# A change to a kernel

A Trainium2 kernel in raw Bass. Each change is traced through the code before it is run; then its result is given, and at the end why.

## The inputs

From the reference program:

~~~python
D_MODEL = 1024
BATCH = 1
SEQ = 512
DEPTH = 1
N_META = 16
GRID_W = 64
Q_BLOCK = 128
HEAD_DIM = 64
ROPE_THETA = 10000.0
EPS = 1e-6
A_HEADS = 8
A_KV_HEADS = 2
A_GROUP = A_HEADS // A_KV_HEADS
A_WIDTH = A_HEADS * HEAD_DIM
A_KV_WIDTH = A_KV_HEADS * HEAD_DIM
B_HEADS = 4
B_VDIM = 2 * HEAD_DIM
B_WIDTH = B_HEADS * B_VDIM
MIX_WIDTH = A_WIDTH + B_WIDTH
IN_WIDTH = A_WIDTH + 2 * A_KV_WIDTH + 3 * B_WIDTH
D_FF = -(-8 * D_MODEL // (3 * 256)) * 256
MLA_HEADS = 8
MLA_Q_RANK = 384
MLA_KV_RANK = 256
MLA_NOPE_DIM = 64
MLA_ROPE_DIM = 32
MLA_V_DIM = 64
MLA_QK_DIM = MLA_NOPE_DIM + MLA_ROPE_DIM
FOX_HEADS = 8
FOX_HEAD_DIM = 64
FOX_WIDTH = FOX_HEADS * FOX_HEAD_DIM
MIX_WIDTH_2 = MLA_HEADS * MLA_V_DIM + FOX_WIDTH
BLOCK_Q = 128
IN_SPLITS = (MLA_Q_RANK, MLA_KV_RANK, MLA_ROPE_DIM, FOX_WIDTH, FOX_WIDTH, FOX_WIDTH, FOX_HEADS)
IN_WIDTH_2 = sum(IN_SPLITS)
PEER_HEADS = 8
N_KEYS = 128
N_EXPERTS = N_KEYS * N_KEYS
PEER_QDIM = 256
PEER_HALF = PEER_QDIM // 2
def setup_inputs(seed=0):
    out = dict(first_inputs(seed))
    for name, value in second_inputs(seed + 1).items():
        if name != "x":
            out[name + "_2"] = value
    return out
def setup_inputs(seed=0):
    import zlib
    import numpy as np
    out = dict(_drawn_inputs(seed))
    spreads = {}
    factors = {'a_q_norm_g': 8.0,
     'a_k_norm_g': 8.0,
     'b_lambda_k1': 8.0,
     'b_lambda_q2': 8.0,
     'b_ada_2': 7.54,
     'norm1_g_2': 8.0,
     'mla_qa_g_2': 8.0,
     'mla_kva_g_2': 8.0,
     'w_uq_2': 2.899,
     'mla_q_g_2': 8.0,
     'mla_k_g_2': 8.0,
     'fox_q_g_2': 8.0,
     'fox_k_g_2': 8.0,
     'norm2_g_2': 8.0}
    for name, (base, spread) in spreads.items():
        noise = np.random.default_rng([zlib.crc32(name.encode()), seed]).standard_normal(out[name].shape)
        drawn = base * np.exp(spread * noise) if base else spread * noise
        out[name] = __import__('jax').numpy.asarray(drawn.astype(out[name].dtype))
    for name, factor in factors.items():
        out[name] = (out[name] * factor).astype(out[name].dtype)
    return out
~~~

## The kernel

This version passes the check below. Parts that the changes do not touch are left out, as marked.

~~~python
from contextlib import ExitStack
import numpy as np
import concourse.bass as bass
from concourse import mybir
ALU = mybir.AluOpType
ACT = mybir.ActivationFunctionType
F32 = mybir.dt.float32
F32R = mybir.dt.float32r
I32 = mybir.dt.int32
U32 = mybir.dt.uint32
AX = mybir.AxisListType
P = 128
D = 1024
KD = D // P
T = 4
META = 16
KEYS = T * P + META
HALF = KEYS // 2
FF = 2816
NF = FF // P
EPS = 1e-6
HD = 64
SCALE = HD ** -0.5
LAM_INIT = 0.2
MLA_QK = 96
MLA_SCALE = MLA_QK ** -0.5
QR, KVR = 384, 256
LAT = 680
HEADS2 = 16
PH, TOPK, NKEYS = 8, 16, 128
SLOTS = PH * TOPK
DT = T - 1
DN = DT * P
# ... lines 34 to 41 stand in the diff
UR, VR, GB, RW = 3, 3, 4, 3
NCAND = 16 + 15 * 8
FIRST_ROW, LAST_ROW = 4, NE - AHEAD
LOW = -3.0e38
MASK = -(2.0 ** 100)
CH = 2048
W_IN, W_OUT = 0, 9
W_GU = W_OUT + 4
W_DOWN = W_GU + NF
W_IN2 = W_DOWN + NF // 2
W_LAT = W_IN2 + 9
W_O2 = W_LAT + 3
W_PQ = W_O2 + 4
NCHUNK = W_PQ + 8
WR = 6
C_G1, C_GF, C_N1, C_N2, C_BADA, C_QA, C_KVA, NCOL = 0, 8, 16, 24, 32, 80, 83, 85
K_ID, K_TRIU, K_MASK, K_ONES, K_IOTA, K_FREQ, NCONST = 0, 128, 256, 384, 512, 528, 544
RA_ROPE, RA_SUB, RA_LAM, NRA = 0, 512, 640, 896
RB_C, RB_MQ, RB_MK, RB_FQ, RB_FK, RB_BF, NRB = 0, 1024, 1120, 1216, 1280, 1344, 1352
TWO_PI = 2.0 * np.pi
# ... lines 62 to 66 left out
def build(nc, wst, wada, x_in, meta_in, cols_in, rowsa_in, rowsb_in, rope_in, const_in, pos_in,
          subk_in, peer_u, peer_v, out):
    ctx = ExitStack()
    with ctx:
        def sb(name, shape, dt=F32):
            return ctx.enter_context(nc.sbuf_tensor(name, shape, dt))
        def sem(name):
            return ctx.enter_context(nc.semaphore(name))
        def cut(arena, at, *dims):
            n = int(np.prod(dims))
            v = arena[:, at:at + n]
# ... lines 78 to 86 left out
        ps = ctx.enter_context(nc.psum_tensor("ps", [P, 8, 512], F32))
# ... lines 88 to 90 left out
        r2 = sb("r2", [P, 17312])
# ... lines 92 to 171 left out
        qktok = [[cut(r2, at, 8, MLA_QK), cut(r2, at + 768, 8, MLA_QK)] for at in (12960, 14496)]
# ... lines 173 to 198 left out
        keys = cut(r1, 10720, NKEYS)
# ... lines 200 to 215 left out
        gst = cut(r2, 16960, 2, T * PH)
        stage = [cut(big, NKEYS * HT * b, NKEYS, HT) for b in range(2)]
        one = [[cut(r1, CHUNK * P * (2 * b + a), CHUNK, P) for a in range(2)] for b in range(4)]
        slotT = [gates[:, 0, 0:384], gates[:, 0, 384:768], r1[:, 10240:10624]]
        xback = [cut(big, 8192 + D * i, D) for i in range(T)]
        hot = cut(r2, 0, 2, SLOTS, TOPK)
# ... lines 222 to 225 left out
        picks = [v.rearrange("p (a s) -> p a s", a=2) for v in (gates[:, 0, 768:1024], r1[:, 10848:11104], rowsb[:, 0:256])]
        gring = cut(big, 0, 2, 2 * DT, GB * HT)
# ... lines 228 to 247 left out
        u_by_key, v_by_key = (w.rearrange("(a b) d -> a b d", b=NKEYS) for w in (peer_u, peer_v))
        xd = nc.dram_tensor("xd", (T, P, D), F32).ap()
        gd = nc.dram_tensor("gd", (2 * DT, P, NKEYS * HT), F32).ap()
# ... lines 251 to 279 left out
        la_rms, la_n, la_tr, la_T, la_acc, la_ev = (
            sem(n) for n in ("la_rms", "la_n", "la_tr", "la_T", "la_acc", "la_ev"))
        mq_red, mq_rms, mq_tok, mq_tr, mq_ev = (sem(n) for n in ("mq_red", "mq_rms", "mq_tok", "mq_tr", "mq_ev"))
        s2_ready, max2, exp2, pt2, pt2_done, av2, o2_done = (
            sem(n) for n in ("s2_ready", "max2", "exp2", "pt2", "pt2_done", "av2", "o2_done"))
        h2_tr, h2_ev, qp_acc, qp_ev, sk_acc, sk_ev = (
            sem(n) for n in ("h2_tr", "h2_ev", "qp_acc", "qp_ev", "sk_acc", "sk_ev"))
        hd_ready, top_done, gate_exp, picks_ready, slot_tr, slot_ready = (
            sem(n) for n in ("hd_ready", "top_done", "gate_exp", "picks_ready", "slot_tr", "slot_ready"))
        one_ready, g_acc, g_ev = (sem(n) for n in ("one_ready", "g_acc", "g_ev"))
        g_out = [[sem(f"g_out{b}{q}") for q in range(4)] for b in range(2)]
        g_in = [sem(f"g_in{i}") for i in range(2)]
        u_load = [sem(f"u_load{i}") for i in range(UR)]
        v_load = [sem(f"v_load{i}") for i in range(VR)]
        keys_acc, u_tr, u_hi_done, u_lo_done, v_hi_done, v_lo_done = (
            sem(n) for n in ("keys_acc", "u_tr", "u_hi_done", "u_lo_done", "v_hi_done", "v_lo_done"))
        a_acc, a_ready, w_done, ew_hi_done, ew_lo_done, v_acc = (
            sem(n) for n in ("a_acc", "a_ready", "w_done", "ew_hi_done", "ew_lo_done", "v_acc"))
        u_in = [sem(f"u_in{i}") for i in range(RW)]
        v_in = [sem(f"v_in{i}") for i in range(RW)]
# ... lines 300 to 306 stand in the diff
        ln_base = [0, 5, 9, 13]
        def chunk(eng, c):
            eng.wait_ge(w_load[c % WR], 16 * (c // WR + 1))
        def high_of(c):
            if c < W_GU:
                return (mid_hi if c < W_OUT + 2 else w2_hi)[:, (c - W_OUT) % 2, :]
            if c < W_LAT:
                return (w_hi if c < W_IN2 else w2_hi)[:, (c - W_GU) % 2, :]
            return (w2_hi if c < W_O2 + 2 else o2_hi)[:, (c - W_O2) % 2, :]
        def split_no(c):
            return c - W_OUT + 1 - (W_O2 - W_LAT if c >= W_O2 else 0)
        def passes(w_parts, h_parts):
            (whi, wlo), (hhi, hlo) = w_parts, h_parts
            return ((whi, hhi), (wlo, hhi), (whi, hlo))
        gate_at = (NF - 5, NF - 3)
        def rows_of(t):
            return P if t < T else META
        pv_jobs = []
        for t in range(T):
            for h in range(8):
                pv_jobs.append((t, 16 * t + h, 1, h))
            for h in range(4):
                pv_jobs.append((t, 16 * t + 8 + 2 * h, 2, h))
# ... lines 330 to 332 left out
        for d in range(SLOTS):
            rows3.append((0, d))
            if d >= 24:
                rows3.append((1, d - 24))
        rows3 += [(1, n) for n in range(SLOTS - 24, SLOTS)]
        def row_step(n):
            return FIRST_ROW + n * (LAST_ROW - FIRST_ROW) // len(rows3)
        def rows_at(i):
            return [n for n in range(len(rows3)) if row_step(n) == i]
        dots_step = [row_step(rows3.index((0, 16 * h + 15))) for h in range(PH)]
        head_step = [max(3 * h, row_step(rows3.index((0, 16 * h))) - 10) for h in range(PH)]
        def tops_at(i):
            return [(h, part) for h in range(PH) for part in range(3) if i == head_step[h] + part]
        def stage_free(eng, n):
            if n >= 2:
                for q in range(4):
                    eng.wait_ge(g_out[n % 2][q], 16 * (n // 2))
        def gates_out(eng, q):
            for b in range(2):
                eng.wait_ge(g_out[b][q], 16 * DT)
        def in_bank(s):
            return 3 if s % 2 and s < 2 * AHEAD else 1
        def acc_bank(j):
# ... lines 356 to 362 stand in the diff
        block = ctx.enter_context(nc.Block())
        @block.sync
        def _(sp):
            for t in range(T):
                sp.dma_start(x[:, t, :], x_in[t]).then_inc(x_in_s[t], 16)
            for c in range(WR):
                sp.dma_start(ring[:, c, :], wst[c]).then_inc(w_load[c], 16)
            whole = (NCHUNK - WR) // WR
            with sp.Fori(0, whole) as i:
                for c in range(WR):
                    sp.wait_ge(w_used, i * WR + (c + 1))
                    sp.dma_start(ring[:, c, :], wst[bass.ds(i * WR + (WR + c), 1), :, :].rearrange("a p n -> p (a n)")
                                 ).then_inc(w_load[c], 16)
            for c in range(WR * (whole + 1), NCHUNK):
                sp.wait_ge(w_used, c - WR + 1)
                sp.dma_start(ring[:, c % WR, :], wst[c]).then_inc(w_load[c % WR], 16)
            def load_u(j):
                if j >= UR:
                    sp.wait_ge(u_tr, 2 * (j - UR) + 2)
                sp.dma_start(uraw[:, j % UR, :], u_by_key[:, j, :]).then_inc(u_load[j % UR], 16)
# ... lines 383 to 401 left out
            sp.wait_ge(g_acc, DT * NCH)
# ... lines 403 to 423 left out
            sp.dma_start(out[DT], xback[DT]).then_inc(y_out, 16)
            for t in range(DT):
# ... lines 426 to 429 left out
        def _(pool):
            pool.memset(qz, 0.0).then_inc(setup_pool, 1)
            def split(c):
# ... lines 433 to 435 left out
                pool.tensor_tensor(w_lo[:, c % WR, :], ring[:, c % WR, :], high_of(c).bitcast(F32),
                                   ALU.subtract).then_inc(w_lo_done, 1)
# ... lines 438 to 441 left out
            split(W_OUT + 2)
            split(W_OUT + 3)
            pool.wait_ge(mixt_ev, T)
            for m in range(48):
                if m == 4:
                    pool.wait_ge(out_acc, 4 * T)
                    pool.dma_start(crow, rowsb_in[:, RB_C:RB_C + D].broadcast_to([P, D])).then_inc(crow_in_s, 16)
                if m >= 4:
                    pool.wait_ge(ada_used, m - 3)
                pool.dma_start(adar[:, m % 4, :], wada[m]).then_inc(ada_load[m % 4], 16)
            pool.wait_ge(gate_ev, 2)
            pool.wait_ge(ln_tr, 13)
            pool.memset(ftok, 0.0)
            pool.drain()
            pool.memset(ftok[:, 0:2, :, HD:HD + 1], 1.0)
            pool.memset(ftok[:, 2:4, :, HD + 1:HD + 2], 1.0)
            pool.drain().then_inc(setup_pool, 1)
            pool.wait_ge(exp2, HEADS2 * (T - 1) + 8)
            split(W_O2)
# ... lines 461 to 475 stand in the diff
                rows, got, done, table = ((urows, u_in, u_row, peer_u), (vrows, v_in, v_row, peer_v))[kind]
                if kind == 0 and n % TOPK == 0:
                    pool.wait_ge(idx_ready, n // TOPK + 1)
                if n >= RW:
                    pool.wait_ge(done, n - RW + 1)
                pool.indirect_dma_start(rows[n % RW], None, table, bass.IndirectOffsetOnAxis(ap=idx[:, n:n + 1], axis=0)
                                        ).then_inc(got[n % RW], 16)
        @block.scalar
        def _(act):
            act.dma_start(const[:], const_in).then_inc(const_in_s, 16)
            act.dma_start(cols[:], cols_in).then_inc(const_in_s, 16)
            act.dma_start(xmeta[0:META, :], meta_in).then_inc(x_in_s[4], 16)
            act.dma_start(ropec, rope_in).then_inc(rope_in_s, 16)
            act.dma_start(ropeg, rowsa_in[:, 0:512].broadcast_to([P, 512])).then_inc(rope_in_s, 16)
            act.dma_start(rowsa[:], rowsa_in[:, 512:NRA].broadcast_to([P, NRA - 512])).then_inc(rope_in_s, 16)
            act.dma_start(rowsb[:], rowsb_in[:, D:NRB].broadcast_to([P, NRB - D])).then_inc(rowsb_in_s, 16)
            act.dma_start(pos[:], pos_in).then_inc(rowsb_in_s, 16)
            def norm(layer, tiles, junk):
                for t in tiles:
# ... lines 495 to 518 left out
            def pj_evac(j):
# ... lines 520 to 525 left out
                if n in (0, 1, 3, 4):
                    h = 4 * n if n < 2 else 8 + 4 * (n - 3)
                    act.activation(qz[0:64, h:h + 4:2, s:s + P], b[0:64], ACT.Copy)
                    act.activation(qz[64:P, h + 1:h + 4:2, s:s + P], b[64:P], ACT.Copy).then_inc(pj_ev, 1)
                elif n == 2:
                    act.activation(kTa[:, :, s:s + r], b[:, :, 0:r], ACT.Copy).then_inc(pj_ev, 1)
                else:
                    act.activation(kTb[:, 2 * (n - 5):2 * (n - 5) + 2, s:s + r], b[:, :, 0:r],
                                   ACT.Copy).then_inc(pj_ev, 1)
            for j, (n, t) in enumerate(pj_jobs):
# ... lines 536 to 538 left out
                if n < 7:
# ... lines 540 to 545 left out
                    if n == 2:
                        act.activation(va[0:r, t, :], b[:, P:256], ACT.Copy)
                    act.activation(raw[0:r, j % 3, 0:w], b[:, 0:w], ACT.Copy)
                else:
                    act.activation(vb[0:r, t, (n - 7) * 256:(n - 6) * 256], b, ACT.Copy)
# ... lines 551 to 557 left out
            def high_part(c):
# ... lines 559 to 561 left out
                act.activation(high_of(c), ring[:, c % WR, :], ACT.Copy).then_inc(w_hi_done, 1)
# ... lines 563 to 570 left out
            def prob_evac(p):
# ... lines 572 to 574 left out
                act.activation(probT[:, p % 2, 0:512], ps[:, 4 + p % 2, :], ACT.Copy).then_inc(pta_done, 1)
# ... lines 576 to 586 left out
            def mix_and_norm(first, layer, junk):
                for t in range(T + 1):
                    if t < T:
                        act.wait_ge(mixt_tr, first + t + 1)
                        act.activation(h_hi[:, :, t * P:(t + 1) * P],
                                       ps[:, 0:2, :].rearrange("p a (b n) -> p (a b) n", n=P),
                                       ACT.Copy).then_inc(mixt_ev, 1)
# ... lines 594 to 600 left out
            def high_act(g):
                if g >= 2:
                    act.wait_ge(w_used, W_DOWN + g - 1)
                act.activation(a_hi[:, g % 2], aT[:, 2 * g:2 * g + 2, :], ACT.Copy).then_inc(a_hi_done, 1)
# ... lines 605 to 608 left out
            for f in range(NF):
# ... lines 610 to 616 left out
                for g in range(2):
                    if f == gate_at[g] + 1:
                        act.wait_ge(gate_acc, g + 1)
                        act.activation(gates[:, g, :].rearrange("p (a b) -> p a b", a=2),
                                       ps[:, 4 + 2 * g:6 + 2 * g, :], ACT.Copy).then_inc(gate_ev, 1)
# ... lines 622 to 632 left out
            def fx_evac(k):
# ... lines 634 to 637 left out
                act.activation(dst[:, h:h + 4, t * P:(t + 1) * P],
                               ps[:, k % 4, :].rearrange("p (a n) -> p a n", a=4), ACT.Copy).then_inc(fx_ev, 1)
            def latent_squares(t):
                for i, (at, n) in enumerate(((0, QR), (QR, KVR))):
                    act.drain()
                    act.activation(lat_junk[:, 0:n], lat[:, t, at:at + n], ACT.Square, scale=n ** -0.5, bias=zero[:],
# ... lines 644 to 647 left out
            for j in range(9 * T):
# ... lines 649 to 654 left out
                if n < 3:
                    first = 256 * ((n + 2) % 3)
                    w = min(256, LAT - first)
                    act.activation(lat[:, t, first:first + w], b[:, 0:w], ACT.Copy)
                elif n < 7:
# ... lines 660 to 664 left out
                    act.activation(fraw[:, k % 2, :], b, ACT.Copy)
                else:
                    act.activation(v_fox[:, t, 256 * (n - 7):256 * (n - 6)], b, ACT.Copy)
# ... lines 668 to 683 left out
            act.activation(pair_r[:, 0, :], ident, ACT.Copy)
            act.activation(pair_r[:, 1, :], maskt, ACT.Copy)
            def latent_evac(t):
                for g in range(4):
                    dst = qT_mla if g < 2 else kT_mla
                    act.wait_ge(mq_tr, 4 * t + g + 1)
                    act.activation(dst[0:MLA_QK, 4 * (g % 2):4 * (g % 2) + 4, t * P:(t + 1) * P],
                                   ps[0:MLA_QK, 6 + g % 2, :].rearrange("p (a n) -> p a n", a=4),
                                   ACT.Copy).then_inc(mq_ev, 1)
            for t in range(T):
# ... lines 694 to 703 left out
                act.activation(qtok, ps[:, 2:4, 0:384].rearrange("p a (b n) -> p a b n", n=MLA_QK), ACT.Copy)
                kv = ps[:, 4:6, :].rearrange("p a (b n) -> p (a b) n", n=P)
                act.activation(ktok[:, :, 0:64], kv[:, :, 0:64], ACT.Copy)
                act.activation(v_mla[:, t, :].rearrange("p (h n) -> p h n", h=8), kv[:, :, 64:P], ACT.Copy)
                act.activation(ktok[:, :, 64:96], each(lat[:, t, 640:672], 8), ACT.Copy)
# ... lines 709 to 718 left out
            for i in range(T * HEADS2 + 1):
# ... lines 720 to 728 left out
                if i >= 1:
# ... lines 730 to 734 left out
                    act.activation(probT2[:, u % 2, 0:n], ps[:, 2 + u % 2, 0:n], ACT.Copy).then_inc(pt2_done, 1)
            mix_and_norm(T, 3, xn4)
            act.wait_ge(h2_tr, 1)
            act.activation(h2.rearrange("p (a b) -> p a b", a=2), ps[:, 4:6, :], ACT.Copy).then_inc(h2_ev, 1)
            def u_high(s):
# ... lines 740 to 742 left out
                act.activation(uT_hi[:, s % 2], ps[:, in_bank(s), :].rearrange("p (k n) -> p k n", k=KD // 2), ACT.Copy
                               ).then_inc(u_hi_done, 1)
            def v_high(i):
# ... lines 746 to 748 left out
                act.activation(v_hi[:, i % 2, :], vraw[:, i % VR, :], ACT.Copy).then_inc(v_hi_done, 1)
            def w_high(i):
# ... lines 751 to 753 left out
                act.activation(ew_hi[:, i % 2, :], w_of[:, i % 2, :], ACT.Copy).then_inc(ew_hi_done, 1)
# ... lines 755 to 760 left out
            def u_rest(s):
# ... lines 762 to 764 left out
                act.activation(uT_lo[:, s % 2], ps[:, in_bank(s), :].rearrange("p (k n) -> p k n", k=KD // 2), ACT.Copy
                               ).then_inc(u_lo_done, 1)
            for c in range(17):
                if c < 16:
                    act.wait_ge(qp_acc, c + 1)
                    if c >= 4:
                        act.wait_ge(sk_acc, c - 3)
                    act.activation(qpT[:, c % 4, :], ps[:, c % 4, :], ACT.Copy).then_inc(qp_ev, 1)
                if c >= 1:
                    act.wait_ge(sk_acc, c)
                    act.activation(scf[:, :, (c - 1) * P:c * P],
                                   ps[:, 4 + (c - 1) % 4, :].rearrange("p (t n) -> p t n", t=T),
                                   ACT.Copy).then_inc(sk_ev, 1)
            def slots_evac(t):
                act.wait_ge(slot_tr, t + 1)
                act.activation(slotT[t], ps[:, 2, 0:384], ACT.Copy).then_inc(slot_ready, 1)
            def half_evac(s):
                if s + 1 < 2 * AHEAD:
                    u_rest(s + 1)
                if s % 2 and s < 2 * AHEAD - 1:
                    gelu(s // 2)
                if s + 2 <= 2 * AHEAD:
                    u_high(s + 2)
            def gate_exps(t):
                act.wait_ge(top_done, 8 * DT - DT + t + 1)
                act.activation(gate[:, t, :], gate[:, t, :], ACT.Exp, bias=zero[:]).then_inc(gate_exp, 1)
            act.wait_ge(qp_acc, 16)
            act.activation(minus, ident, ACT.Copy, scale=-1.0).then_inc(minus_ready, 1)
            act.wait_ge(x_out, 16 * T)
            u_high(0)
            u_high(1)
# ... lines 796 to 805 stand in the diff
                    h, at = n * CHUNK // HT, n * CHUNK % HT
# ... lines 807 to 814 stand in the diff
                        act.wait_ge(g_ev, n + 1)
                        for q in range(4):
                            act.dma_start(gd[h][:, 32 * HT * q:32 * HT * q + 32 * HT],
                                          stage[h % 2][:, 32 * q:32 * q + 32, :].rearrange("p e t -> p (e t)")).then_inc(g_out[h % 2][q], 16)
                    for s in halves_after(n):
                        half_evac(s)
            for s in range(2 * LAST, 2 * AHEAD):
                half_evac(s)
            w_high(0)
            v_high(0)
            def gate_exp3(h):
                act.wait_ge(top3, h + 1)
                g = gate[:, DT, TOPK * h:TOPK * h + TOPK]
                act.activation(g, g, ACT.Exp, bias=zero[:]).then_inc(gate3, 1)
            def gelu3(h):
                act.wait_ge(dots_done, h + 1)
                d = dots[:, TOPK * h:TOPK * h + TOPK]
                act.activation(d, d, ACT.Gelu_apprx_tanh, bias=zero[:]).then_inc(gelu_done, 1)
            for i in range(NE):
                s = 2 * (i + AHEAD)
# ... lines 835 to 843 left out
                for h in range(PH):
# ... lines 845 to 849 left out
        def _(v):
# ... lines 851 to 853 left out
            def norm(layer, tiles, buf):
# ... lines 855 to 862 left out
                def evac(t):
# ... lines 864 to 872 left out
                    if layer == 3:
# ... lines 874 to 876 left out
                        v.tensor_tensor(dst, dst, over(shift, n), ALU.add).then_inc(ln_hT, 1)
                        return
                    at = slice(t * P, t * P + n)
                    full, high, low = (h_full if layer == 1 else h2_full)[:, :, at], h_hi[:, :, at], (h_lo if layer == 1 else h2_lo)[:, :, at]
                    v.tensor_tensor(full, src, over(g, n), ALU.mult)
                    v.drain()
                    if layer == 2:
                        v.tensor_tensor(full, full, over(mod[:, 0:KD], n), ALU.add)
# ... lines 885 to 887 left out
                    v.tensor_tensor(low, full, high.bitcast(F32), ALU.subtract).then_inc(ln_hT, 1)
# ... lines 889 to 904 left out
            def pj_reduce(j):
# ... lines 906 to 908 left out
                v.tensor_reduce(qst[0:r, j % 4, 0, 0:hh],
                                sqb[0:r, j % 2, 0:64 * hh].rearrange("p (h d) -> p h d", h=hh), AX.X, ALU.add)
# ... lines 911 to 913 left out
            def pj_rope(j):
# ... lines 915 to 935 left out
                if n == 2:
                    dst = tok[0:r, j % 3, :].rearrange("p (h two d) -> p h two d", h=2, two=2)
                    rb3 = rb[0:r, 0:w].rearrange("p (h d) -> p h d", h=hh)
                    v.tensor_tensor(dst[:, :, 0, :], straight, rb3, ALU.add)
                    v.tensor_tensor(dst[:, :, 1, :], straight, rb3, ALU.add)
                    v.drain().then_inc(pj_tok, 1)
                else:
                    v.tensor_tensor(tok[0:r, j % 3, :], ra[0:r, :], rb[0:r, :], ALU.add).then_inc(pj_tok, 1)
# ... lines 944 to 953 left out
            v.tensor_reduce(neglam[:, 0:2], xr[:, 0:128].rearrange("p (a d) -> p a d", a=2), AX.X,
                            ALU.add).then_inc(once_dve, 1)
            v.wait_ge(once_act, LAM_EXP)
            v.tensor_tensor(neglam[:, 0:1], neglam[:, 3:4], neglam[:, 2:3], ALU.subtract)
            v.drain()
            v.tensor_scalar(neglam[:, 1:2], neglam[:, 0:1], LAM_INIT, None, ALU.subtract)
            v.drain()
            def low_part(c):
                v.wait_ge(w_hi_done, split_no(c))
                v.tensor_tensor(w_lo[:, c % WR, :], ring[:, c % WR, :], high_of(c).bitcast(F32),
                                ALU.subtract).then_inc(w_lo_done, 1)
            def mixed_low(first, t, low):
                v.wait_ge(mixt_ev, first + t + 1)
                at = slice(t * P, (t + 1) * P)
                v.tensor_tensor(low[:, :, at], ps[:, 0:2, :].rearrange("p a (b n) -> p (a b) n", n=P),
                                h_hi[:, :, at].bitcast(F32), ALU.subtract).then_inc(mixt_lo, 1)
            def score_max(s):
                v.wait_ge(s_ready, s + 1)
                v.tensor_reduce(sst[:, 0, s:s + 1], ps[:, 2 * (s % 2):2 * (s % 2) + 2, 0:HALF], AX.XY, ALU.max)
                v.drain()
                v.tensor_scalar(sst[:, 1, s:s + 1], sst[:, 0, s:s + 1], -SCALE, None, ALU.mult).then_inc(max_ready, 1)
            def finish_probs(i):
# ... lines 976 to 979 left out
                if n == 2:
# ... lines 981 to 984 left out
                    v.scalar_tensor_tensor(out=prob[:, s % 4, :], in0=prob[:, (s + 1) % 4, :], scalar=coef[:, c:c + 1],
                                           in1=prob[:, s % 4, :], op0=ALU.mult, op1=ALU.add)
# ... lines 987 to 992 left out
            def head_out(i):
# ... lines 994 to 1000 left out
                else:
                    at = 512 + P * h
                    v.tensor_scalar(mixed[:, t, at:at + P], ps[:, 6 + i % 2, o:o + P], sst[:, 3, s:s + 1], None,
# ... lines 1004 to 1015 left out
            for t in range(T):
# ... lines 1017 to 1020 left out
                v.tensor_reduce(ost[:, 0, 4 * t:4 * t + 4], sqo.rearrange("p (h d) -> p h d", h=4), AX.X,
                                ALU.add).then_inc(sub_sq, 1)
# ... lines 1023 to 1033 left out
            def low_act(g):
                v.wait_ge(a_hi_done, g + 1)
                v.tensor_tensor(a_lo[:, g % 2], aT[:, 2 * g:2 * g + 2, :], a_hi[:, g % 2].bitcast(F32),
                                ALU.subtract).then_inc(a_lo_done, 1)
            scaled, evac = norm(1, range(T), xn1)
            for t in range(T):
                if t + 1 < T:
                    mixed_low(0, t + 1, h_lo)
                for n in range(4):
                    v.wait_ge(out_acc, 4 * t + n + 1)
                    xs = x[:, t, 256 * n:256 * n + 256]
                    v.tensor_tensor(xs, xs, ps[:, 4 + n, 0:256], ALU.add).then_inc(out_add, 1)
# ... lines 1046 to 1052 left out
            v.tensor_scalar(ctmp, ctmp, 1.0, None, ALU.add)
# ... lines 1054 to 1058 left out
            def modulation(m):
                v.wait_ge(ada_load[m % 4], 16 * (m // 4 + 1))
                v.tensor_tensor_reduce(out=adar[:, m % 4, :], in0=adar[:, m % 4, :], in1=crow, scale=1.0, scalar=0.0,
                                       op0=ALU.mult, op1=ALU.add, accum_out=mod[:, m:m + 1])
                v.drain().then_inc(ada_used, 1)
            for f in range(NF):
# ... lines 1065 to 1071 left out
                if f == 16:
                    v.tensor_tensor(mod[:], mod[:], cols[:, C_BADA:C_BADA + 48], ALU.add)
                    v.drain()
                for g in range(2):
                    if f == gate_at[g] - 1:
                        scale = mod[:, 24 * g + KD:24 * g + 2 * KD]
                        gain = cols[:, C_N1 + KD * g:C_N1 + KD * g + KD]
                        v.scalar_tensor_tensor(out=gs[:, g, :], in0=scale, scalar=1.0, in1=gain, op0=ALU.add, op1=ALU.mult)
# ... lines 1080 to 1086 left out
            for t in range(T):
                for half in range(2):
                    v.wait_ge(down_acc, 2 * t + half + 1)
                    xs = x[:, t, 512 * half:512 * half + 512]
                    v.tensor_tensor(xs, xs, ps[:, 2 * t + half, :], ALU.add).then_inc(down_add, 1)
# ... lines 1092 to 1104 left out
            v.tensor_tensor(y.rearrange("p (t h) -> p t h", t=T), lat[:, :, 672:680],
                            each(rowsb[:, RB_BF - D:RB_BF - D + 8], T), ALU.add)
# ... lines 1107 to 1111 left out
            v.tensor_tensor(logf[:, 2, :], logf[:, 2, :], logf[:, 1, :], ALU.subtract).then_inc(once_dve, 1)
# ... lines 1113 to 1119 left out
            for q, quarter in ((2, 0.25), (3, 0.0)):
                red = trig[:, q, :]
                v.tensor_scalar(turn, ang, 1.0 / TWO_PI, quarter, ALU.mult, ALU.add)
                v.drain()
                v.tensor_scalar(turn, turn, ROUND, None, ALU.add)
                v.drain()
                v.tensor_scalar(turn, turn, ROUND, None, ALU.subtract)
                v.drain()
                src = ang
                for part in (PI2_A, PI2_B, PI2_C):
                    v.scalar_tensor_tensor(out=red, in0=turn, scalar=-part, in1=src, op0=ALU.mult, op1=ALU.add)
                    v.drain()
                    src = red
                if quarter:
                    v.tensor_scalar(red, red, float(np.pi / 2), None, ALU.add)
# ... lines 1135 to 1145 left out
            for k in range(17):
                if k < 16:
                    v.wait_ge(p2_ev, 3 * T + k + 1)
                    v.tensor_reduce(fst[:, 0, k, :], fsq.rearrange("p (h d) -> p h d", h=4), AX.X, ALU.add).then_inc(fx_red, 1)
# ... lines 1150 to 1153 left out
                if k >= 1:
# ... lines 1155 to 1170 left out
                    at = HD if isk else HD + 1
                    h = 4 * ((n - 3) % 2)
                    v.tensor_copy(buf[:, :, at], fcum[:, 1 if isk else 0, t, h:h + 4])
# ... lines 1174 to 1195 left out
            for t in range(T):
# ... lines 1197 to 1199 left out
                v.tensor_reduce(mst[:, 0, t, :].rearrange("p (a b) -> p a b", a=2), msq, AX.X, ALU.add).then_inc(mq_red, 1)
# ... lines 1201 to 1213 left out
                for i, buf in bufs:
# ... lines 1215 to 1220 left out
                    v.tensor_tensor(lo, rp[:, 0], rp[:, 1], ALU.subtract)
                    v.tensor_tensor(hi, rp[:, 2], rp[:, 3], ALU.add)
                    v.drain().then_inc(mq_tok, 1)
            for i in range(T * HEADS2 + 2):
                if i < T * HEADS2:
                    t, h = i // HEADS2, i % HEADS2
                    v.wait_ge(s2_ready, i + 1)
                    v.tensor_reduce(sst2[:, 0, i:i + 1], ps[:, i % 2, 0:(t + 1) * P], AX.X, ALU.max)
# ... lines 1229 to 1245 left out
            for t in range(T):
                if t + 1 < T:
                    mixed_low(T, t + 1, mid_lo)
                for n in range(4):
# ... lines 1250 to 1254 left out
                    v.tensor_tensor(xs, xs, tmp, ALU.add).then_inc(out_add, 1)
# ... lines 1256 to 1260 left out
            for t in range(DT):
# ... lines 1262 to 1264 left out
                v.tensor_tensor(hd_lo[:, :, t * P:t * P + P], full, hd_hi[:, :, t * P:t * P + P].bitcast(F32),
                                ALU.subtract).then_inc(hd_ready, 1)
            def key_tops(t, h):
                keep = topi[:, t, :].rearrange("p (a h k) -> p a h k", a=2, h=PH)[:, :, h, :]
                halves_in = [sc[:, (t * PH + h) * 256 + P * a:(t * PH + h) * 256 + P * a + P] for a in range(2)]
# ... lines 1270 to 1281 left out
            def pair_tops(t, h):
                c0, c1 = cand[:, 0, :], cand[:, 1, :]
                keep = besti[:, t, TOPK * h:TOPK * h + TOPK]
                v.tensor_scalar(c0[:, 0:16], topv[:, 1, :], topv[:, 0, 0:1], None, ALU.add)
                v.tensor_tensor(c0[:, 16:NCAND].rearrange("p (a b) -> p a b", a=15), over(topv[:, 0, 1:16], 8),
                                each(topv[:, 1, 0:8], 15), ALU.add)
# ... lines 1288 to 1292 left out
                v.drain()
                v.max(bestv[:, 8:16], c1)
                v.drain()
                v.max_index(keep[:, 8:16], bestv[:, 8:16], c1)
                return v.tensor_scalar(gate[:, t, TOPK * h:TOPK * h + TOPK], bestv, bestv[:, 0:1], None, ALU.subtract)
            def pair_ranks(pairs, raw, both, carry):
                v.tensor_scalar(raw[:, 0, :], pairs, 3, None, ALU.logical_shift_right)
                v.tensor_scalar(raw[:, 1, :], pairs, 7, None, ALU.bitwise_and)
                v.drain()
                v.tensor_copy(both, raw)
                v.drain()
                v.tensor_scalar(carry, both[:, 0, :], 1.0, 8.0, ALU.is_equal, ALU.mult)
                v.drain()
                v.tensor_scalar(both[:, 0, :], both[:, 0, :], 1.0, 0.0, ALU.subtract, ALU.max)
                v.tensor_tensor(both[:, 1, :], both[:, 1, :], carry, ALU.add)
                v.drain()
            def rank_hot(a):
                v.tensor_tensor(hot[:, a], over(ranks[:, a, :], TOPK), each(iota, SLOTS), ALU.is_equal)
                return v.drain()
# ... lines 1312 to 1324 stand in the diff
                v.drain()
# ... lines 1326 to 1338 stand in the diff
                                uT_hi[:, s % 2].bitcast(F32), ALU.subtract).then_inc(u_lo_done, 1)
            def v_low(i):
                v.wait_ge(v_hi_done, i + 1)
                v.tensor_tensor(v_lo[:, i % VR, :], vraw[:, i % VR, :], v_hi[:, i % 2, :].bitcast(F32),
                                ALU.subtract).then_inc(v_lo_done, 1)
            def w_mul(i):
                b = i // GB
                if i % GB == 0:
                    v.wait_ge(g_in[b % 2], 16 * (b // 2 + 1))
                v.wait_ge(a_ready, i + 1)
                if i >= 2:
                    v.wait_ge(v_acc, i - 1)
                v.tensor_tensor(w_of[:, i % 2, :].rearrange("p (t n) -> p t n", t=2 * DT), gring[:, b % 2, :, HT * (i % GB):HT * (i % GB) + HT],
                                act_ring[i % AHEAD].rearrange("p (t n) -> p t n", t=2 * DT), ALU.mult).then_inc(w_done, 1)
            def w_low(i):
                v.wait_ge(ew_hi_done, i + 1)
                v.tensor_tensor(ew_lo[:, i % 2, :], w_of[:, i % 2, :], ew_hi[:, i % 2, :].bitcast(F32),
                                ALU.subtract).then_inc(ew_lo_done, 1)
            for h in range(PH):
                v.wait_ge(sk_ev, 2 * h + 2)
                for t in range(DT):
# ... lines 1360 to 1370 stand in the diff
                    n = t * NCH + c
                    if n >= 4:
                        v.wait_ge(g_acc, n - 3)
                    v.tensor_tensor(one[n % 4][0], each(keys, CHUNK), over(slotT[t][:, CHUNK * c:CHUNK * c + CHUNK], NKEYS),
                                    ALU.is_equal)
                    for k in range(CHUNK):
                        at = CHUNK * c + k
                        mk = v.tensor_scalar(one[n % 4][1][:, k, :], keys, slotT[t][:, P + at:P + at + 1],
                                             slotT[t][:, 2 * P + at:2 * P + at + 1], ALU.is_equal, ALU.mult)
# ... lines 1380 to 1387 stand in the diff
            v_low(0)
            w_low(0)
            def picks3(h):
                for a in range(2):
                    v.tensor_copy(topf3[:, a, :], topi[:, DT, SLOTS * a + TOPK * h:SLOTS * a + TOPK * h + TOPK])
                pair_ranks(besti[:, DT, TOPK * h:TOPK * h + TOPK], bits3, ranks3, wrap3)
                for a in range(2):
                    v.tensor_tensor(hot3, over(ranks3[:, a, :], TOPK), each(iota, TOPK), ALU.is_equal)
                    v.drain()
                    v.tensor_tensor(hot3, hot3, each(topf3[:, a, :], TOPK), ALU.mult)
                    v.drain()
                    v.tensor_reduce(e3[:, a, :], hot3, AX.X, ALU.add)
                    v.drain()
                v.scalar_tensor_tensor(out=expf, in0=e3[:, 0, :], scalar=float(NKEYS), in1=e3[:, 1, :], op0=ALU.mult, op1=ALU.add)
                v.drain()
                v.tensor_copy(idx[:, TOPK * h:TOPK * h + TOPK], expf).then_inc(idx_ready, 1)
            def weights3(h):
                at = slice(TOPK * h, TOPK * h + TOPK)
                s = DT * PH + h
                v.wait_ge(gate3, h + 1)
                v.tensor_reduce(gst[:, 0, s:s + 1], gate[:, DT, at], AX.X, ALU.add)
# ... lines 1409 to 1412 left out
                v.scalar_tensor_tensor(out=wts[:, at], in0=dots[:, at], scalar=gst[:, 1, s:s + 1], in1=gate[:, DT, at],
                                       op0=ALU.mult, op1=ALU.mult)
                v.drain()
            def dot_row(n):
                v.wait_ge(u_in[n % RW], 16 * (n // RW + 1))
                v.tensor_tensor_reduce(out=urows[n % RW], in0=urows[n % RW], in1=h2, scale=1.0, scalar=0.0, op0=ALU.mult,
                                       op1=ALU.add, accum_out=dots[:, n:n + 1]).then_inc(u_row, 1)
                if n % TOPK == TOPK - 1:
                    v.drain().then_inc(dots_done, 1)
            def add_row(n):
# ... lines 1423 to 1426 left out
                v.scalar_tensor_tensor(out=yacc[:, n % 2, :], in0=vrows[n % RW], scalar=wts[:, n:n + 1], in1=yacc[:, n % 2, :],
                                       op0=ALU.mult, op1=ALU.add).then_inc(v_row, 1)
# ... lines 1429 to 1434 left out
            def finish3():
                v.drain()
                v.tensor_tensor(yacc[:, 0, :], yacc[:, 0, :], yacc[:, 1, :], ALU.add)
# ... lines 1438 to 1441 left out
                v.tensor_tensor(xback[DT], xback[DT], yacc[:, 0, :], ALU.add).then_inc(y_ready, 1)
# ... lines 1443 to 1446 left out
            for i in range(NE):
# ... lines 1448 to 1462 left out
                for h, part in tops_at(i):
                    if part == 0:
                        key_tops(DT, h)
                        v.drain()
                    elif part == 1:
                        pair_tops(DT, h).then_inc(top3, 1)
# ... lines 1469 to 1474 left out
            for t in range(DT):
# ... lines 1476 to 1479 left out
                v.tensor_tensor(xt, xt, y, ALU.add).then_inc(y_ready, 1)
        @block.tensor
        def _(pe):
# ... lines 1483 to 1552 left out
            def values(i):
                t, s, n, h = pv_jobs[i]
                pe.wait_ge(pta_done, i + 1)
                pe.wait_ge(ptb_done, i + 1)
                if i >= 2:
                    pe.wait_ge(o_done, i - 1)
                for k in range(T + 1):
                    r = rows_of(k)
                    vals = va[0:r, k, :] if n == 1 else vb[0:r, k, P * h:P * h + P]
                    mm = pe.matmul(ps[:, 6 + i % 2, P:2 * P], probT[0:r, i % 2, P * k:P * k + P],
                                   vals, start=(k == 0), stop=(k == T))
                mm.then_inc(av_ready, 1)
            for i in range(NPV + 2):
# ... lines 1566 to 1571 left out
                if i >= 2:
                    values(i - 2)
# ... lines 1574 to 1608 left out
            for f in range(NF):
# ... lines 1610 to 1621 left out
                if f in gate_at:
                    g = gate_at.index(f)
# ... lines 1624 to 1694 left out
            for t in range(T):
                pe.wait_ge(la_n, t + 1)
                for k in range(5):
                    bank, at = (0, P * k) if k < 3 else (1, P * (k - 3))
                    mm = pe.transpose(ps[:, bank, at:at + P], latn[:, P * k:P * k + P], ident)
# ... lines 1700 to 1752 left out
            for k in range(KD):
                mm = pe.transpose(ps[:, 4 + k // 4, P * (k % 4):P * (k % 4) + P], hT[:, k, DT * P:T * P], ident)
# ... lines 1755 to 1779 left out
            def u_transposes(s):
# ... lines 1781 to 1789 left out
                for k in range(KD // 2):
                    at = P * (KD // 2 * half + k)
                    mm = pe.matmul(ps[:, in_bank(s), P * k:P * k + P], uraw[:, j % UR, at:at + P], ident, is_transpose=True,
# ... lines 1793 to 1818 left out
            def experts_out(i, tiles):
# ... lines 1820 to 1822 left out
                    for half in range(2):
                        for n, (vv, w) in enumerate(passes((v_hi[:, i % 2], v_lo[:, i % VR]), (ew_hi[:, i % 2], ew_lo[:, i % 2]))):
                            mm = pe.matmul(ps[:, 2 + 2 * t + half, :], w[:, P * t:P * t + P], vv[:, 512 * half:512 * half + 512],
                                           start=(i == 0 and n == 0), stop=(i == NE - 1 and n == 2))
                if tiles[-1] == DT - 1:
                    mm.then_inc(v_acc, 1)
            def slot_transposes(t):
                pe.wait_ge(picks_ready, t + 1)
                if t >= 1:
                    pe.wait_ge(slot_ready, t)
                for k, src in enumerate((picks[t][:, 0, :], picks[t][:, 1, :], gate[:, t, :])):
                    mm = pe.transpose(ps[:, 2, P * k:P * k + P], src, ident)
                mm.then_inc(slot_tr, 1)
            pe.wait_ge(qp_ev, 16)
            pe.wait_ge(sk_ev, 16)
            pe.wait_ge(hd_ready, DT)
            pe.matmul(ps[:, 2, 0:NKEYS], ones, triu, start=True, stop=True).then_inc(keys_acc, 1)
            u_transposes(0)
            u_transposes(1)
            pe.wait_ge(minus_ready, 1)
# ... lines 1843 to 1849 stand in the diff
                    n = t * NCH + c
                    pe.wait_ge(one_ready, n + 1)
                    if n >= 3:
                        pe.wait_ge(g_ev, n - 2)
                    for k in range(CHUNK):
                        mm = pe.matmul(ps[:, 5 + n % 3, P * k:P * k + P], one[n % 4][0][:, k, :], one[n % 4][1][:, k, :],
                                       start=True, stop=True)
                    mm.then_inc(g_acc, 1)
                    if t < DT - 1 and c == 16:
                        slot_transposes(t + 1)
                    for s in halves_after(n):
                        half_in(s)
            for s in range(2 * LAST, 2 * AHEAD):
                half_in(s)
            pe.wait_ge(a_ready, AHEAD - 1)
            for i in range(NE):
                s = 2 * (i + AHEAD)
                if i + AHEAD < NE:
                    u_transposes(s + 1)
                    experts_out(i, [0])
# ... lines 1870 to 1879 left out
def kernel(**inputs):
# ... lines 1881 to 1884 left out
    g = {k: _np.asarray(v) for k, v in inputs.items()}
# ... lines 1886 to 1930 left out
    arrays = {
# ... lines 1932 to 1934 left out
        "subk_in": g["sub_keys_2"].reshape(16, NKEYS, P).transpose(2, 0, 1).reshape(P, CH),
        "peer_u": g["peer_u_2"], "peer_v": g["peer_v_2"],
    }
    arrays = {k: _np.ascontiguousarray(v) for k, v in arrays.items()}
    nc = _bacc.Bacc("TRN2", target_bir_lowering=False, num_devices=1)
    args = {n: nc.dram_tensor(n, a.shape, _mybir.dt.from_np(a.dtype), kind="ExternalInput").ap()
            for n, a in arrays.items()}
# ... lines 1942 to 1945 left out
~~~

## The check

Each version is built for the chip and then run in the instruction-level simulator with its race detector on. The run must end, and the outputs must be finite and agree with the reference within bounds. A version can fail by a data race, a semaphore race, a deadlock, NaN or inf, wrong values, a read of memory that it has not written, or a refusal by the build. The simulator fills memory that was never written with NaN and refuses most reads of bytes that still belong to an earlier tile. The race detector takes semaphore waits and drains, with what follows from them, as order. Queue order serves between TensorE's matmuls and transposes, except in the row-tile case below; on another engine it does not order a compute instruction's write after an earlier compute instruction's read, whatever the distance. It also counts as data races, when nothing orders them, two engines on one PSUM bank and 32-partition quadrant, reads included; two matmuls from different row tiles of one tiling mode into one bank and quadrant; and two Pool instructions in which different Q7 cores both read or both write the same 16 partitions, the cores being counted from each operand's start partition. A wait on an engine's compute instruction covers its earlier compute instructions. Most reads of SBUF or PSUM bytes last written under another tensor's name are refused, padding included.

## Change 1, to the kernel above

~~~diff
--- before.py
+++ after.py
@@ -34,8 +34,9 @@
 NE = NKEYS
 AHEAD = 26
 INX = 10
-FIRST = 9
+FIRST = 8
 LAST = AHEAD - 3
+LOOKUPS = {2: 6, 6: 4}
 HT = P // 2
 CHUNK = 4
 NCH = P // CHUNK
@@ -300,7 +301,6 @@
         top3, gate3, idx_ready, dots_done, gelu_done, u_row, v_row = (
             sem(n) for n in ("top3", "gate3", "idx_ready", "dots_done", "gelu_done", "u_row", "v_row"))
         y_ready, y_out, x_out, x_back = sem("y_ready"), sem("y_out"), sem("x_out"), sem("x_back")
-        ranks_ready, hot_ready = sem("ranks_ready"), sem("hot_ready")
         minus_ready, u_less = sem("minus_ready"), sem("u_less")
         pj_jobs = [(n, t) for n in range(9) for t in range(T + (n in (2, 5, 6, 7, 8)))]
         QK = sum(n < 7 for n, _ in pj_jobs)
@@ -356,7 +356,12 @@
             return 4 if j % 2 == 0 and j < AHEAD else 0
         HALVES = 2 * (LAST - FIRST)
         def halves_after(n):
-            done = [2 * FIRST + HALVES * m // (DT * NCH) for m in (n, n + 1)]
+            extra = sum(LOOKUPS.values())
+            done = []
+            for m in (n, n + 1):
+                t, c = m // NCH, m % NCH
+                past = m + extra * min(t, DT - 1) + sum(w for at, w in LOOKUPS.items() if at < c and t < DT - 1)
+                done.append(2 * FIRST + HALVES * past // (DT * NCH + extra * (DT - 1)))
             return range(done[0], done[1])
         def each_pick(a):
             return topf[:, a, :].rearrange("p (h r) -> p h r", h=PH).unsqueeze(2).broadcast_to([P, PH, TOPK, TOPK])
@@ -461,15 +466,6 @@
             split(W_O2 + 1)
             pool.wait_ge(w_used, W_PQ)
             pool.dma_start(subk, subk_in).then_inc(subk_in_s, 16)
-            def slot_keys(t):
-                pool.wait_ge(ranks_ready, t + 1)
-                for a in range(2 if t else 1):
-                    hk = hot[:, a].rearrange("p (h k) r -> p h k r", h=PH)
-                    mk = pool.tensor_tensor(hk, hk, each_pick(a), ALU.mult)
-                mk.then_inc(hot_ready, 1)
-            slot_keys(0)
-            for t in range(1, DT):
-                slot_keys(t)
             for q in range(2, 4):
                 gates_out(pool, q)
             for kind, n in rows3:
@@ -796,10 +792,13 @@
             u_rest(0)
             for s in range(2 * FIRST):
                 half_evac(s)
-                if s in (11, 13, 15):
-                    gate_exps((s - 11) // 2)
-                if s == 15:
+                if s == 4:
+                    gate_exps(0)
+                if s == 10:
                     slots_evac(0)
+                if s == 14:
+                    gate_exps(1)
+                    gate_exps(2)
             for t in range(DT):
                 for c in range(NCH):
                     n = t * NCH + c
@@ -807,8 +806,8 @@
                     if at == 0:
                         stage_free(act, h)
                     act.wait_ge(g_acc, n + 1)
-                    act.activation(stage[h % 2][:, :, at:at + CHUNK].rearrange("p e t -> p t e"),
-                                   ps[:, 5 + n % 3, :].rearrange("p (t e) -> p t e", t=CHUNK), ACT.Copy).then_inc(g_ev, 1)
+                    act.activation(stage[h % 2][:, :, at:at + CHUNK],
+                                   ps[:, 5 + n % 3, :].rearrange("p (t e) -> p e t", t=CHUNK), ACT.Copy).then_inc(g_ev, 1)
                     if t < DT - 1 and c == 16:
                         slots_evac(t + 1)
                     if at + CHUNK == HT:
@@ -1312,13 +1311,15 @@
             def tile_ranks(t):
                 v.tensor_copy(topf.rearrange("p a s -> p (a s)"), topi[:, t, :])
                 pair_ranks(besti[:, t, :], rank_bits, ranks, wrap)
-                if t == 0:
-                    rank_hot(0).then_inc(ranks_ready, 1)
-                    rank_hot(1)
-                else:
-                    rank_hot(0)
-                    rank_hot(1).then_inc(ranks_ready, 1)
-            def tile_picks(t):
+            def tile_keys(t, a):
+                rank_hot(a)
+                hk = hot[:, a].rearrange("p (h k) r -> p h k r", h=PH)
+                v.tensor_tensor(hk, hk, each_pick(a), ALU.mult)
+                v.drain()
+                v.tensor_reduce(picks[t][:, a, :], hot[:, a], AX.X, ALU.add)
+                if a:
+                    v.drain().then_inc(picks_ready, 1)
+            def tile_gates(t):
                 v.wait_ge(gate_exp, t + 1)
                 g = gate[:, t, :].rearrange("p (h k) -> p h k", h=PH)
                 v.tensor_reduce(gst[:, 0, PH * t:PH * t + PH], g, AX.X, ALU.add)
@@ -1326,13 +1327,6 @@
                 v.reciprocal(gst[:, 1, PH * t:PH * t + PH], gst[:, 0, PH * t:PH * t + PH])
                 v.drain()
                 v.tensor_tensor(g, g, over(gst[:, 1, PH * t:PH * t + PH], TOPK), ALU.mult)
-                if t == 0:
-                    hk = hot[:, 1].rearrange("p (h k) r -> p h k r", h=PH)
-                    v.tensor_tensor(hk, hk, each_pick(1), ALU.mult)
-                    v.drain()
-                v.wait_ge(hot_ready, t + 1)
-                v.tensor_reduce(picks[t], hot, AX.X, ALU.add)
-                v.drain().then_inc(picks_ready, 1)
             def u_low(s):
                 v.wait_ge(u_hi_done, s + 1)
                 v.tensor_tensor(uT_lo[:, s % 2], ps[:, in_bank(s), :].rearrange("p (k n) -> p k n", k=KD // 2),
@@ -1360,11 +1354,14 @@
                     key_tops(t, h)
                     v.drain()
                     pair_tops(t, h).then_inc(top_done, 1)
-            tile_ranks(0)
+                    if h == PH - 1 and t == 0:
+                        tile_ranks(0)
+                        tile_keys(0, 0)
+                        tile_gates(0)
+                        tile_keys(0, 1)
             v.wait_ge(keys_acc, 1)
             v.tensor_scalar(keys, ps[:, 2, 0:NKEYS], 1.0, None, ALU.subtract)
             v.drain()
-            tile_picks(0)
             for t in range(DT):
                 v.wait_ge(slot_ready, t + 1)
                 for c in range(NCH):
@@ -1380,8 +1377,10 @@
                     mk.then_inc(one_ready, 1)
                     if t < DT - 1 and c == 2:
                         tile_ranks(t + 1)
+                        tile_gates(t + 1)
+                        tile_keys(t + 1, 0)
                     if t < DT - 1 and c == 6:
-                        tile_picks(t + 1)
+                        tile_keys(t + 1, 1)
             u_low(2 * AHEAD)
             gates_out(v, 1)
             w_mul(0)
@@ -1843,7 +1842,7 @@
             u_rest(0)
             for s in range(2 * FIRST):
                 half_in(s)
-                if s == 15:
+                if s == 10:
                     slot_transposes(0)
             for t in range(DT):
                 for c in range(NCH):
~~~

### Trace

1. Hunks in order.
 - Constants: `FIRST` 9→8, new `LOOKUPS = {2: 6, 6: 4}`.
 - Semaphores `ranks_ready`, `hot_ready` removed.
 - `halves_after(n)`: new spacing of the half steps.
 - Pool: `slot_keys` and its calls removed; `hot` and `topf` lose their Pool user.
 - Scalar: `gate_exps(0)` at s == 4, `slots_evac(0)` (bank 2) at s == 10, `gate_exps(1)` and `gate_exps(2)` at s == 14.
 - Scalar: gate evacuation AP of `stage` and banks 5 to 7 reordered.
 - Vector: `tile_keys` and `tile_gates` replace `tile_picks`, and `tile_ranks` loses its `rank_hot` calls; among others they touch `topf`, `ranks`, `hot`, `picks`, `gst`, `gate`, `picks_ready`, `gate_exp`.
 - Vector: tile 0's lookups move inside the tops loop, before the `keys` read of bank 2.
 - Vector: later tiles' lookups at c == 2 and c == 6.
 - TensorE: `slot_transposes(0)` (bank 2) from s == 15 to s == 10.

2. `halves_after`. extra = 10, DT*NCH = 3*32 = 96, HALVES = 2*(23-8) = 30, divisor 96+20 = 116. n = 0: m = 0 gives 16 and m = 1 gives 16 + 30//116 = 16, so the range is empty. At m = 3 (t 0, c 3) past = 3+6 = 9; at m = 7, 7+10 = 17. Tile boundary m = 32: t = 1, c = 0, past = 32+10 = 42; m = 31 gives 31+10 = 41, which is monotone. Middle m = 64: 64+20 = 84, giving 16+21 = 37. Last m = 96: t = 3, min(3,2) = 2, past = 116, giving 16+30 = 46 = 2*LAST. The loops before cover s 0 to 15 and those after cover 46 to 51. Every s is issued once, by the same function on Scalar and TensorE. Closed.

3. Evacuation AP. Old form: output "p e t -> p t e", input "(t e) -> p t e". New form: output `stage[...][:, :, at:at + CHUNK]` is [P, 128, 4] as e, t; input "(t e) -> p e t" is [P, 128, 4]. The elements pair up identically. The input is a strided fp32 PSUM read, which Scalar may do. Closed.

4. Does the earlier Scalar and TensorE schedule deadlock with Vector? Vector runs h outer, t inner. At h = 7, t = 0 `top_done` reaches 21+1 = 22. `gate_exps(0)` waits 8*3-3+0+1 = 22. It follows `half_evac(4)`, and the printed pre-phase work uses `u_rest` on Scalar for the low halves. Vector then waits `gate_exp` >= 1 in `tile_gates(0)` and gets it. `tile_keys(0, 1)` raises `picks_ready` to 1. TensorE at s == 10 waits for that 1 and Scalar's `slots_evac(0)` waits `slot_tr` 1. Vector goes on to tiles 1 and 2 (`top_done` 23, 24), and `gate_exps(1)`, `gate_exps(2)` at s == 14 wait for 23 and 24. No cycle among the printed waits.

5. `tile_keys` hazards on Vector. `rank_hot(a)` writes `hot[:, a]` and drains; the multiply is drained before the reduce. After `tile_keys(0, 0)`, its reduce's read of `hot[:, 0]` is followed by the drain inside `tile_gates(0)`. `tile_keys(0, 1)` ends in a drain before `tile_ranks(1)` overwrites `topf`. The gate normalisation has no drain right behind it, but `rank_hot` drains before `picks_ready` rises, so the transpose of `gate[:, t, :]` is covered. Shapes: [P, 128, 16] reduced along X to `picks[t][:, a, :]` [P, 128]. Closed.

6. Removed Pool block: which waits went with it? `hot_ready` and `ranks_ready` ordered only Pool against Vector on `hot` and `topf`, and Pool no longer touches those. Pool's later row fetches still wait in `gates_out(pool, q)`, which follows `g_out`, `g_ev`, `g_acc`, `one_ready`, and so all of Vector's lookups. Closed.

7. Does `hot` (r2 columns 0 to 4095) lie over `sc` columns that `key_tops(1, 7)` and `key_tops(2, 7)` still have to read? The placement of `sc` is in lines left out, so this is not settled and carries no weight.

8. Bank 2. TensorE writes it first: `pe.matmul(ps[:, 2, 0:NKEYS], ones, triu, ...).then_inc(keys_acc, 1)`. Vector reads it: `v.wait_ge(keys_acc, 1)` then `v.tensor_scalar(keys, ps[:, 2, 0:NKEYS], 1.0, None, ALU.subtract)`. TensorE writes it again in `slot_transposes(0)`: `pe.transpose(ps[:, 2, P * k:P * k + P], src, ident)` for k = 0, 1, 2, columns 0 to 383. Question: what holds the k = 0 transpose until Vector has read columns 0 to 127?

9. Before the change Vector's order was: `keys` read, drain, `tile_picks(0)`, whose last drain raised `picks_ready` to 1. TensorE's `pe.wait_ge(picks_ready, t + 1)` therefore also covered the read. After the change, the increment comes from `tile_keys(0, 1)` at h = 7, t = 0. Behind it Vector still has `key_tops(1, 7)`, `pair_tops(1, 7)`, `key_tops(2, 7)`, `pair_tops(2, 7)`, and only then the `keys` read. `picks_ready` = 1 no longer covers the read.

10. Other edges from the read to the transpose? In `slot_transposes(0)` the `if t >= 1` wait is skipped. The `half_in` steps up to s = 10 come before it, and a wait there on something Vector does after the tops would have to be met before `one_ready` even begins. The low halves of this phase are on Scalar. Vector's first later signal is `one_ready`, behind `slot_ready` 1, which itself follows the transposes; a TensorE wait on it before `slot_transposes(0)` would be a deadlock. So no such edge can exist. In the other direction, Vector's read waits only for `keys_acc`, met long before, and its last other wait, `gate_exp` 1, is raised at Scalar's s == 4, before TensorE's s == 10 transpose is evacuated. Neither direction is ordered.

11. Scalar's `slots_evac(0)` reads `ps[:, 2, 0:384]` after `slot_tr` 1, equally unordered with Vector's read of the same bank and quadrants. The Trainium skill's PSUM page says that two different engines on one bank and 32-partition quadrant collide, reads against reads included, and that the hardware does not arbitrate. If the transposes land first, `keys` would hold transposed picks minus 1, so the values would be damaged as well.

12. Later tiles: `slot_transposes(1)` at c == 16 follows `one_ready`, which follows the `keys` drain, so only tile 0 is exposed. `gates[:, 0, ...]` used by `picks[0]` and `slotT[0]` is touched earlier than before, but its last earlier use lies behind the score waits.

13. Ranking: the certain fault is the missing order between Vector's `keys` read of bank 2 and TensorE's `slot_transposes(0)`, with Scalar's evacuation a second pair on the same bank. It holds on every schedule and the race detector would report it before outputs are compared. The possible `sc` overlay is unsettled and would surface later. The forecast is a data race on PSUM bank 2.

Verdict before the run: it fails with a data race (chance of passing: 4 in 100).

### Result

The version failed with a data race.

~~~text
RaceCondition: Single-core race (core 0)
READ(r2) without proper synchronization with prior op WRITE(r2) which is DVE instruction #1735, but this READ is only synchronized with DVE instructions through #1734.
Prior Instruction I-9544 : DVE MaxIndex out=[dt.uint32@r2_set+16056:[[17312, 128], [1, 8]]] in=[dt.float32@r2_set+14904:[[17312, 128], [1, 8]], dt.float32@r2_set+14760:[[17312, 128], [1, 136]]] 
Current Instruction I-9547 : DVE TensorScalarPtr out=[dt.uint32@r2_set+14368:[[17312, 128], [1, 128]]] in=[dt.uint32@r2_set+15936:[[17312, 128], [1, 128]], 3] op0=AluOpType.logical_shift_right reverse0=False op1=AluOpType.bypass reverse1=False apply_transpose=False is_tensor_scalar_addr=False is_scalar_tensor_tensor=False is_tensor_tensor_scan=False negate_second_output=False 
~~~

## Trying a fix

The message names two Vector instructions. I-9544, `v.max_index(keep[:, 8:16], bestv[:, 8:16], c1)`, writes 8 columns of r2 from 16056. I-9547, the first shift in `pair_ranks`, reads 128 columns from 15936. Since 15936 + 16 * 7 + 8 = 16056, this is head 7's second half in `besti[:, 0, :]`. `pair_tops(0, 7)` ends with `max_index` and an undrained `tensor_scalar`; the new call `tile_ranks(0)` inside the tops loop then follows at once, where tiles 1 and 2 with their drains used to come between. A repair needs a wait or an explicit drain before the shift in `tile_ranks(0)` reads `besti`. Steps 8 to 11 found another missing order: the `keys` read of bank 2 comes after `picks_ready` rises. Moving that read and a drain in front of `tile_ranks(0)` supplies both orders and keeps the early lookups.

~~~diff
--- before.py
+++ after.py
@@ -1356,10 +1356,11 @@
                     pair_tops(t, h).then_inc(top_done, 1)
                     if h == PH - 1 and t == 0:
+                        v.wait_ge(keys_acc, 1)
+                        v.tensor_scalar(keys, ps[:, 2, 0:NKEYS], 1.0, None, ALU.subtract)
+                        v.drain()
                         tile_ranks(0)
                         tile_keys(0, 0)
                         tile_gates(0)
                         tile_keys(0, 1)
-            v.wait_ge(keys_acc, 1)
-            v.tensor_scalar(keys, ps[:, 2, 0:NKEYS], 1.0, None, ALU.subtract)
             v.drain()
             for t in range(DT):
~~~

The drain completes `besti` before the shift reads it, and `picks_ready` now follows the bank 2 read, so the transposes and `slots_evac(0)` are ordered behind it. `keys_acc` waits for `sk_ev` 16, which Vector already awaits at head 7, and for `hd_ready`, raised before the tops, so no cycle appears. The remaining risk is step 7: if `sc` lies under `hot` in r2, the early lookups would spoil scores of tile 1 and give wrong values. Chance of passing: 72 in 100.

The patched version gave wrong values.

~~~text
output 0 (1, 512, 1024): relative error 8.877e-02 (under 2e-2 is asked for); farthest at (0, 147, 663): 3.754638433456421 for -9.791149139404297
~~~

### A second try, on top of the first

The run no longer reports a race, so both missing orders are closed, and the fault step 7 left open now shows. Row 147 lies in tile 1 (128 to 255). Its last scores, for head 7, are read by `key_tops(1, 7)` from `sc` columns (8 + 7) * 256 = 3840 to 4095. `tile_keys(0, 1)` runs before that and writes `hot[:, 1]`, r2 columns 2048 to 4095. The placement of `sc` is left out, but likely it starts r2, so tile 1's head 7 lies under `hot[:, 1]` while tile 0's scores, under `hot[:, 0]`, are finished. Change 1 set this off by moving the lookups before tile 1's last tops. A repair can hold them until `key_tops(1, 7)` has read. Running them at `t == 1` does so and still precedes tile 2, whose scores would start at 4096.

~~~diff
--- before.py
+++ after.py
@@ -1355,5 +1355,5 @@
                     v.drain()
                     pair_tops(t, h).then_inc(top_done, 1)
-                    if h == PH - 1 and t == 0:
+                    if h == PH - 1 and t == 1:
                         v.wait_ge(keys_acc, 1)
                         v.tensor_scalar(keys, ps[:, 2, 0:NKEYS], 1.0, None, ALU.subtract)
~~~

`key_tops(1, 7)` and its drain now precede every write of `hot`, and tiles 2 and 3 would lie above column 4095. `gate_exps(0)` still waits only for `top_done` 22, raised before the block, and `gate_exps(1)` for 23, now also raised before it, so no cycle arises. The `keys` read and drain stay ahead of `tile_ranks(0)`. The remaining risk is that `sc` lies elsewhere and tile 1 is spoiled by another overlay. Chance of passing: 87 in 100.

The patched version passed the check.

The pass confirms both patches together. Moving the block from `t == 0` to `t == 1` alone turned wrong values into a pass, which fits the second try's guess at the left-out placement of `sc`. That placement is inferred and its columns stay unshown: another overlay of the block's writes on data of tile 1 would give the same two results. No run tested the bank 2 order alone, and the patched version was not run on a chip. It cures the faults and gives up the lookups' start before tile 1's last tops.

## Why change 1 failed

The rule that decides the race is the check's: a Vector read after a Vector write needs a drain or a wait. The last `v.drain()` in `pair_tops` stands before its final `max_index`. Before the change, the drains of `key_tops(1, 7)` to `pair_tops(2, 7)` covered tile 0's picks.

The second fault needs another rule: where two arrays share columns, the new one may be written into those columns only after the last read of what the old one holds in them. A drain does not help when the write comes first. If `sc` is cut from `r2` as `hot` is, which the left-out lines would have to show, both lie in one tensor, so no read is refused and only the values show the fault. Before the change, every lookup followed the whole tops loop.

For the chip, the Trainium skill's VectorE page says that engine order alone leaves such a read stale, but that one intervening Vector op removed it in its measurements. In the failing version two stand between. The cases it names are a statistic used as the next op's scalar operand and a `tensor_copy` of the tail of a tile just written, so harm from this pair is unclear (not run).

The trace in hindsight. The outcome was reached by a wrong cause. Step 13 decided it: "The forecast is a data race on PSUM bank 2"; the reported race is on r2. Step 5 closed the Vector hazards after looking only inside the lookups; it never tested the read of `besti` against the undrained tail of `pair_tops(0, 7)`.

The bank 2 fault of steps 8 to 11 stands by the code, but no run shows it. The patched version lacks it: the `keys` read now precedes `tile_keys(0, 1)`, whose drain raises `picks_ready`.

Step 7 asked the right question about `sc`, and step 13 was right that the overlay would surface later. For tile 1 the runs point to yes: with the lookups before `key_tops(1, 7)` the values were wrong, and with them after tile 1's tops they were right. For tile 2 they show no harm, since the patched version still runs `key_tops(2, 7)` after tile 0's lookups and passes.

To carry over. When a block of Vector work is moved up to follow a helper directly, list what the helper writes after its last drain and check each against the block's first reads. Check which semaphore increment used to cover reads that the block has now overtaken. Check also whether the block writes columns that the overtaken work still has to read.
